# A change to a kernel

A Trainium2 kernel in Tile. Each change is traced through the code before it is run; then its result is given, and at the end why.

## The inputs

From the reference program:

~~~python
D_MODEL = 1024
BATCH = 1
SEQ = 256
DEPTH = 2
GRID_W = 64
NA_HEADS = 8
NA_HEAD_DIM = 64
NA_WIDTH = NA_HEADS * NA_HEAD_DIM
NA_KH = 8
NA_KW = 16
NA_QB = 16
NA_KB = NA_QB + NA_KW
NA_NCB = GRID_W // NA_QB
HY_WIDTH = D_MODEL - NA_WIDTH
D_MIX = NA_WIDTH + HY_WIDTH
SHORT_CONV = 3
FILTER_EMB = 33
FILTER_ORDER = 64
DECAY_TARGET = 1e-2
FAST_DECAY_PCT = 0.3
SLOW_DECAY_PCT = 1.5
MAX_DECAY = math.log(DECAY_TARGET) / FAST_DECAY_PCT
MIN_DECAY = math.log(DECAY_TARGET) / SLOW_DECAY_PCT
D_FF = 2816
PLE_DIM = 256
EPS = 1e-6
kernel_name = 'hybrid_na_hyena_macaron_block'
_drawn_inputs = setup_inputs
def setup_inputs(seed: int = 0) -> dict:
    key = jax.random.key(seed)
    ks = iter(jax.random.split(key, 40))
    def nrm(shape, scale):
        return jax.random.normal(next(ks), shape, jnp.float32) * scale
    def gain(shape):
        return 1.0 + nrm(shape, 0.02)
    D = DEPTH
    return {
        'x': nrm((BATCH, SEQ, D_MODEL), 1.0),
        'p': nrm((DEPTH, BATCH, SEQ, PLE_DIM), 1.0),
        'g_ffa': gain((D, D_MODEL)),
        'w_ffa_gate': nrm((D, D_MODEL, D_FF), D_MODEL ** -0.5),
        'w_ffa_up': nrm((D, D_MODEL, D_FF), D_MODEL ** -0.5),
        'w_ffa_down': nrm((D, D_FF, D_MODEL), D_FF ** -0.5),
        'g_mix': gain((D, D_MODEL)),
        'w_in': nrm((D, D_MODEL, 3 * NA_WIDTH + 3 * HY_WIDTH), D_MODEL ** -0.5),
        'na_rpb': nrm((D, NA_HEADS, 2 * NA_KH - 1, 2 * NA_KW - 1), 0.02),
        'w_sc': nrm((D, SHORT_CONV, 3 * HY_WIDTH), SHORT_CONV ** -0.5),
        'b_sc': nrm((D, 3 * HY_WIDTH), 0.02),
        'w_f1': nrm((D, FILTER_EMB, FILTER_ORDER), FILTER_EMB ** -0.5),
        'b_f1': nrm((D, FILTER_ORDER), 0.02),
        'w_f2': nrm((D, FILTER_ORDER, FILTER_ORDER), FILTER_ORDER ** -0.5),
        'b_f2': nrm((D, FILTER_ORDER), 0.02),
        'w_f3': nrm((D, FILTER_ORDER, FILTER_ORDER), FILTER_ORDER ** -0.5),
        'b_f3': nrm((D, FILTER_ORDER), 0.02),
        'w_f4': nrm((D, FILTER_ORDER, 2 * HY_WIDTH), FILTER_ORDER ** -0.5),
        'filt_freq': gain((D, FILTER_ORDER)),
        'hy_bias': nrm((D, HY_WIDTH), 1.0),
        'g_out': gain((D, D_MIX)),
        'w_out': nrm((D, D_MIX, D_MODEL), D_MIX ** -0.5),
        'g_ffb': gain((D, D_MODEL)),
        'w_ffb_gate': nrm((D, D_MODEL, D_FF), D_MODEL ** -0.5),
        'w_ffb_up': nrm((D, D_MODEL, D_FF), D_MODEL ** -0.5),
        'w_ffb_down': nrm((D, D_FF, D_MODEL), D_FF ** -0.5),
        'g_ple': gain((D, D_MODEL)),
        'w_ple_gate': nrm((D, D_MODEL, D_MODEL), D_MODEL ** -0.5),
        'w_ple_proj': nrm((D, PLE_DIM, D_MODEL), PLE_DIM ** -0.5),
        'g_final': gain((D_MODEL,)),
    }
def setup_inputs(seed=0):
    import zlib
    import numpy as np
    out = dict(_drawn_inputs(seed))
    spreads = {}
    factors = {'g_ffa': 3.857,
     'na_rpb': 5.227,
     'b_f1': 8.0,
     'b_f2': 8.0,
     'b_f3': 8.0,
     'filt_freq': 8.0,
     'g_out': 9.646,
     'g_ffb': 7.36,
     'g_ple': 64.0,
     'g_final': 8.604}
    for name, (base, spread) in spreads.items():
        noise = np.random.default_rng([zlib.crc32(name.encode()), seed]).standard_normal(out[name].shape)
        drawn = base * np.exp(spread * noise) if base else spread * noise
        out[name] = __import__('jax').numpy.asarray(drawn.astype(out[name].dtype))
    for name, factor in factors.items():
        out[name] = (out[name] * factor).astype(out[name].dtype)
    return out
~~~

## The kernel

This version passes the check below. Lines that stand in the diff are not repeated here, as marked.

~~~python
import math
from contextlib import ExitStack
import numpy as np
import concourse.bass as bass
import concourse.tile as tile
from concourse import mybir
from concourse.masks import make_identity
from concourse._compat import with_exitstack
F32 = mybir.dt.float32
F32R = mybir.dt.float32r
I32 = mybir.dt.int32
AF = mybir.ActivationFunctionType
ALU = mybir.AluOpType
AX = mybir.AxisListType
P = 128
T = 256
D = 1024
DEPTH = 2
KD = D // P
DFF = 2816
NF = DFF // P
NH = 8
# ... lines 23 to 28 stand in the diff
PIECES = 2 * NF + 2 * 11 + 12 + 4 + 4 + 1
INV2PI = float(np.float32(1.0 / (2.0 * math.pi)))
MAGIC = 12582912.0
C1 = 6.28125
C2 = float(np.float32(round((2.0 * math.pi - C1) * 2**20) / 2**20))
C3 = float(np.float32(2.0 * math.pi - C1 - C2))
PI_LO = 3.1415925
@with_exitstack
def hybrid_trunk(ctx: ExitStack, tc: tile.TileContext, w, xT, pT, rpb, small, wf, zT, dft, idft, decay, out):
    nc = tc.nc
# ... lines 39 to 51 stand in the diff
        return f"{s}{uid[0]}"
    def bank():
        return psp.tile([P, 512], F32, tag="ps", name=nm("ps"))
    def t2(dt=F32, s="t"):
        return k2.tile([P, 512], dt, tag="k2", name=nm(s))
    def t1(dt=F32, s="s"):
        return k1.tile([P, T], dt, tag="k1", name=nm(s))
    def v2(ap):
        return ap.rearrange("p (a b) -> p a b", a=2)
    def f(ap):
        return ap.bitcast(F32)
    def mm3(o, lh, ll, rh, rl, start, stop):
        PE.matmul(o, lh, rh, start=start, stop=False)
        PE.matmul(o, lh, rl, start=False, stop=False)
        PE.matmul(o, ll, rh, start=False, stop=stop)
    def split(src, h, l):
# ... lines 68 to 112 stand in the diff
        def next(self):
            if self.at % 16 == 0:
                self.cur = piece()
            h, l = self.cur[self.at % 16 // HALF]
# ... lines 117 to 194 stand in the diff
            V.tensor_mul(a, s, gu[:, T:])
# ... lines 196 to 203 stand in the diff
            for k in range(NF):
                wh, wl = ws.next()
# ... lines 206 to 247 stand in the diff
            a = t1()
            V.tensor_scalar(a, ps, col(i, C_BF + n), col(i, C_FREQ), op0=ALU.add, op1=ALU.mult)
            q = t1()
            V.tensor_scalar(q, a, INV2PI, MAGIC, op0=ALU.mult, op1=ALU.add)
            V.tensor_scalar(q, q, -MAGIC, None, op0=ALU.add)
            for cc in (C1, C2, C3):
                V.scalar_tensor_tensor(a, q, -cc, a, op0=ALU.mult, op1=ALU.add)
            V.tensor_scalar(a, a, PI_LO, -PI_LO, op0=ALU.min, op1=ALU.max)
            y = t1()
# ... lines 257 to 313 stand in the diff
            for k in range(4):
                c = 4 * half + k
                h, l = got[k // 2]
                h = h[:, (k % 2) * 4 : (k % 2) * 4 + 4].rearrange("p a b -> p (a b)")
                l = l[:, (k % 2) * 4 : (k % 2) * 4 + 4].rearrange("p a b -> p (a b)")
# ... lines 319 to 349 stand in the diff
            split(q[:, T:], kh, kl)
            qh, ql = t2(F32R), t2(F32R)
            G.memset(f(qh), 0.0)
            G.memset(f(ql), 0.0)
            for par in range(2):
                rs, cs = slice(64 * par, 64 * par + 64), slice(T * par, T * par + T)
                split(q[rs, :T], qh[rs, cs], ql[rs, cs])
# ... lines 357 to 371 stand in the diff
                mm3(b[:, tt * T : (tt + 1) * T], qh[:, qs], ql[:, qs], kh, kl, True, True)
            s = t2()
            V.scalar_tensor_tensor(v2(s), v2(b), 0.125, bias, op0=ALU.mult, op1=ALU.add)
            mx = sp.tile([P, 2], F32, tag="mx", name=nm("mx"))
            V.tensor_reduce(mx, v2(s), axis=AX.X, op=ALU.max, negate=True)
            e = t2()
            su = sp.tile([P, 2], F32, tag="su", name=nm("su"))
            for tt in range(2):
                cs = slice(tt * T, (tt + 1) * T)
                S.activation(e[:, cs], s[:, cs], AF.Exp, bias=mx[:, tt : tt + 1], accum_out=su[:, tt : tt + 1])
            ri = sp.tile([P, 2], F32, tag="ri", name=nm("ri"))
# ... lines 383 to 389 stand in the diff
            for kt in range(2):
                for tt in range(2):
                    PE.transpose(
                        b[:, kt * T + tt * P : kt * T + (tt + 1) * P],
                        e[:, tt * T + kt * P : tt * T + (kt + 1) * P],
                        ident,
                    )
            h, l = t2(F32R), t2(F32R)
# ... lines 398 to 404 stand in the diff
            for par in range(2):
                for kt in range(2):
                    cs = slice((pair % 2) * 256 + par * P, (pair % 2) * 256 + (par + 1) * P)
                    ks = slice(kt * T, (kt + 1) * T)
# ... lines 409 to 435 stand in the diff
                    y[:, : T - 1], uu[:, 1:], col(i, C_SC + 24 + ch), y[:, : T - 1], op0=ALU.mult, op1=ALU.add
# ... lines 437 to 478 stand in the diff
            for m in (a, 2 + a):
                b = bank()
                for tt in range(2):
# ... lines 482 to 511 stand in the diff
            for n, m in enumerate((0, 2, 1, 3)):
                cs = slice(c * P, (c + 1) * P)
                mm3(ps, yf[m][0][:, cs], yf[m][1][:, cs], idft_h[:, m], idft_l[:, m], n == 0, n == 3)
# ... lines 515 to 523 stand in the diff
        ph, pl = t2(F32R), t2(F32R)
        split(pr, ph, pl)
        wp = Tiles()
        pps = []
        for c in range(0, KD, 2):
            b = bank()
            for j in range(2):
                for k in range(2):
                    wh, wl = wp.next()
                    ks = slice(k * T, (k + 1) * T)
                    mm3(b[:, j * T : (j + 1) * T], wh, wl, ph[:, ks], pl[:, ks], k == 0, k == 1)
# ... lines 535 to 548 stand in the diff
            S.activation(s, g, AF.Sigmoid)
# ... lines 550 to 572 stand in the diff
        nc.sync.dma_start(out[c], o)
# ... lines 574 to 596 stand in the diff
    fw = (fb[None, :] * wv[:, None]).astype(np.float32)
    zT = np.zeros((P, T), np.float32)
    zT[:33] = np.concatenate([tl[:, None], np.cos(fw), -np.sin(fw)], axis=1).T
    deltas = np.abs(np.linspace(math.log(1e-2) / 1.5, math.log(1e-2) / 0.3, HY, dtype=np.float32))
# ... lines 601 to 613 stand in the diff
def _weights(a):
    out = np.empty((DEPTH * PIECES * 16, P, P), np.float32)
    at = 0
    def put(t):
        nonlocal at
        t = t.reshape(-1, P, P)
        out[at : at + len(t)] = t
        at += len(t)
    def swiglu(i, s):
        g, u = _tiles(a[f"w_ff{s}_gate"][i]), _tiles(a[f"w_ff{s}_up"][i])
        put(np.stack([g, u], axis=1))
        put(_tiles(a[f"w_ff{s}_down"][i]))
    for i in range(DEPTH):
# ... lines 627 to 634 stand in the diff
        put(wo[:, 4:])
        swiglu(i, "b")
        put(_tiles(a["w_ple_proj"][i]))
        put(_tiles(a["w_ple_gate"][i]))
    assert at == len(out)
    return np.ascontiguousarray(out.reshape(-1, 16, P, P).transpose(0, 2, 1, 3)).reshape(-1, P, 16 * P)
def _layout(a):
    small = np.zeros((P, DEPTH * NCOL + 8), np.float32)
    def cols(v):
        return v.reshape(-1, P).T
    for i in range(DEPTH):
        b = i * NCOL
        for c, name in ((C_FFA, "g_ffa"), (C_MIX, "g_mix"), (C_OUT, "g_out"), (C_FFB, "g_ffb"), (C_PLE, "g_ple")):
            small[:, b + c : b + c + 8] = cols(a[name][i])
        for j in range(3):
            small[:, b + C_SC + 12 * j : b + C_SC + 12 * (j + 1)] = cols(a["w_sc"][i, j])
        small[:, b + C_BSC : b + C_BSC + 12] = cols(a["b_sc"][i])
        small[:, b + C_HYB : b + C_HYB + 4] = cols(a["hy_bias"][i])
        for j, name in enumerate(("b_f1", "b_f2", "b_f3", "filt_freq")):
            small[:64, b + C_BF + j] = a[name][i]
    small[:, DEPTH * NCOL :] = cols(a["g_final"])
    wf = np.zeros((DEPTH, P, 3 * P + 2 * HY), np.float32)
    for i in range(DEPTH):
        wf[i, :33, 0:64] = a["w_f1"][i]
        wf[i, :64, P : P + 64] = a["w_f2"][i]
        wf[i, :64, 2 * P : 2 * P + 64] = a["w_f3"][i]
# ... lines 661 to 667 stand in the diff
        "xT": a["x"][0].T.reshape(KD, P, T),
        "pT": a["p"][:, 0].transpose(0, 2, 1),
        "rpb": rpb,
        "small": small,
        "wf": wf,
        "zT": zT,
        "dft": dft,
        "idft": idft,
        "decay": decay,
    }
def kernel(**inputs):
    import concourse.bacc as bacc
    from concourse.bass_utils import run_bass_kernel_spmd
    arrays = {k: np.ascontiguousarray(v) for k, v in _layout({k: np.asarray(v) for k, v in inputs.items()}).items()}
    nc = bacc.Bacc("TRN2", target_bir_lowering=False, num_devices=1)
    args = [
        nc.dram_tensor(f"in_{k}", list(v.shape), mybir.dt.from_np(v.dtype), kind="ExternalInput").ap()
        for k, v in arrays.items()
    ]
    args.append(nc.dram_tensor("out_T", [KD, P, T], F32, kind="ExternalOutput").ap())
    with tile.TileContext(nc) as tc:
        hybrid_trunk(tc, *args)
    r = run_bass_kernel_spmd(nc, [{f"in_{k}": v for k, v in arrays.items()}], core_ids=[0])
    return np.ascontiguousarray(r.results[0]["out_T"].reshape(D, T).T).reshape(1, T, D)
~~~

## The check

Each version is built for the chip and then run in the instruction-level simulator with its race detector on. The run must end, and the outputs must be finite and agree with the reference within bounds. A version can fail by a data race, a semaphore race, a deadlock, NaN or inf, wrong values, a read of memory that it has not written, or a refusal by the build. The simulator fills memory that was never written with NaN and refuses most reads of bytes that still belong to an earlier tile. Tile gives a tile its slot at its first write; tiles of one tag take their slots in the order in which the code first writes them, while other ready work may be reordered; a deadlock over slots is found when the kernel is built.

## Change 1, to the kernel above

~~~diff
--- before.py
+++ after.py
@@ -23,6 +23,7 @@
 HY = 512
 EPS = 1e-6
 HALF = 8
+ORDERED = set()
 C_FFA, C_MIX, C_OUT, C_FFB, C_PLE = 0, 8, 16, 24, 32
 C_SC, C_BSC, C_HYB, C_BF, C_FREQ = 40, 76, 88, 92, 95
 NCOL = 96
@@ -39,13 +40,15 @@
     V, S, G, PE = nc.vector, nc.scalar, nc.gpsimd, nc.tensor
     cp = ctx.enter_context(tc.tile_pool(name="const", bufs=1))
     rawp = ctx.enter_context(tc.tile_pool(name="raw", bufs=3))
-    whp = ctx.enter_context(tc.tile_pool(name="wh", bufs=5))
-    wlp = ctx.enter_context(tc.tile_pool(name="wl", bufs=5))
-    k2 = ctx.enter_context(tc.tile_pool(name="k2", bufs=28))
-    k1 = ctx.enter_context(tc.tile_pool(name="k1", bufs=16))
+    whp = ctx.enter_context(tc.tile_pool(name="wh", bufs=6))
+    wlp = ctx.enter_context(tc.tile_pool(name="wl", bufs=6))
+    k2 = ctx.enter_context(tc.tile_pool(name="k2", bufs=36))
+    k1 = ctx.enter_context(tc.tile_pool(name="k1", bufs=18))
     sp = ctx.enter_context(tc.tile_pool(name="small", bufs=8))
     bp = ctx.enter_context(tc.tile_pool(name="bias", bufs=2))
     psp = ctx.enter_context(tc.tile_pool(name="ps", bufs=8, space=bass.MemoryType.PSUM))
+    if ORDERED:
+        ctx.enter_context(tc.manual_schedule(engines=ORDERED))
     uid = [0]
     def nm(s):
         uid[0] += 1
@@ -68,45 +71,60 @@
         S.copy(h, src)
         V.tensor_sub(l, src, f(h))
     sm = cp.tile([P, DEPTH * NCOL + 8], F32, name="sm")
-    nc.sync.dma_start(sm, small)
     x = [cp.tile([P, T], F32, name=f"x{c}") for c in range(KD)]
-    for c in range(KD):
-        nc.sync.dma_start(x[c], xT[c])
     def col(i, c):
         return sm[:, i * NCOL + c : i * NCOL + c + 1]
-    ident = cp.tile([P, P], F32, name="ident")
-    make_identity(nc, ident)
     onesf = cp.tile([P, P], F32, name="onesf")
     V.memset(onesf, 1.0)
     ones = cp.tile([P, P], F32R, name="ones")
     V.tensor_copy(ones, onesf)
-    xgh = [cp.tile([P, T], F32R, name=f"xgh{c}") for c in range(KD)]
-    xgl = [cp.tile([P, T], F32R, name=f"xgl{c}") for c in range(KD)]
+    warm = sp.tile([P, 2], F32, tag="warm", name="warm")
+    S.activation(warm, onesf[:, 0:2], AF.Silu)
+    ident = cp.tile([P, P], F32, name="ident")
+    make_identity(nc, ident)
     rb = cp.tile([P, T], F32, name="rb")
     acc = cp.tile([P, T], F32, name="acc")
     dft_h = cp.tile([P, 2, 512], F32R, name="dft_h")
     dft_l = cp.tile([P, 2, 512], F32R, name="dft_l")
     idft_h = cp.tile([P, 4, T], F32R, name="idft_h")
     idft_l = cp.tile([P, 4, T], F32R, name="idft_l")
-    spec = [[cp.tile([P, 512], F32, name=f"spec{i}_{m}") for m in range(5)] for i in range(DEPTH)]
+    spec = [cp.tile([P, 512], F32, name=f"spec{m}") for m in range(4)]
     class Stream:
         n = 0
-    def piece():
+        halves = 0
+        pool_every = 0
+    def low(l, src, h):
+        Stream.halves += 1
+        e = G if Stream.pool_every and Stream.halves % Stream.pool_every == 0 else V
+        e.tensor_sub(l, src, f(h))
+    def load():
         raw = rawp.tile([P, 16, P], F32, tag="raw", name=nm("raw"))
         src = w[Stream.n].rearrange("p (a b) -> p a b", b=P)
-        if Stream.n < 2:
+        if Stream.n == 0:
+            nc.sync.dma_start(sm, small)
+            for q in range(4):
+                nc.sync.dma_start(raw[:, 4 * q : 4 * q + 4], src[:, 4 * q : 4 * q + 4])
+                for c in ((0, 1, 2), (3, 4, 5, 6, 7), (), ())[q]:
+                    nc.sync.dma_start(x[c], xT[c])
+        elif Stream.n == 1:
             nc.sync.dma_start(raw[:, :HALF], src[:, :HALF])
             nc.sync.dma_start(raw[:, HALF:], src[:, HALF:])
         else:
             nc.sync.dma_start(raw, src)
         Stream.n += 1
-        got = []
-        for hf in range(2):
-            h = whp.tile([P, HALF, P], F32R, tag="wh", name=nm("wh"))
-            l = wlp.tile([P, HALF, P], F32R, tag="wl", name=nm("wl"))
-            split(raw[:, hf * HALF : (hf + 1) * HALF], h, l)
-            got.append((h, l))
-        return got
+        return raw
+    def parted(raw, hf, step):
+        h = whp.tile([P, HALF, P], F32R, tag="wh", name=nm("wh"))
+        l = wlp.tile([P, HALF, P], F32R, tag="wl", name=nm("wl"))
+        for a in range(0, HALF, step):
+            src = raw[:, hf * HALF + a : hf * HALF + a + step]
+            S.copy(h[:, a : a + step], src)
+            low(l[:, a : a + step], src, h[:, a : a + step])
+        return h, l
+    def piece():
+        first = Stream.n == 0
+        raw = load()
+        return [parted(raw, hf, 4 if first else HALF) for hf in range(2)]
     class Tiles:
         def __init__(self):
             self.at, self.cur = 0, None
@@ -117,78 +135,87 @@
             j = self.at % HALF
             self.at += 1
             return h[:, j], l[:, j]
-    def square_into(dst, src, first):
-        if first:
-            G.tensor_mul(dst, src, src)
+    sumsq = []
+    scaled = []
+    def inputs():
+        xs = list(scaled)
+        scaled.clear()
+        return [t[:, :T] for t in xs], [t[:, T:] for t in xs]
+    def square_into(c):
+        if c == 0:
+            G.tensor_mul(acc, x[0], x[0])
+            sumsq.clear()
+            return
+        q = t1(s="q")
+        S.activation(q, x[c], AF.Square)
+        if c < KD - 1:
+            G.tensor_add(acc, acc, q)
         else:
-            q = t1(s="q")
-            S.activation(q, src, AF.Square)
-            G.tensor_add(dst, dst, q)
+            sumsq.extend([acc, q])
     def prep(i, cg, c):
         g = col(i, cg + c)
-        S.activation(xgh[c], x[c], AF.Copy, scale=g)
-        V.scalar_tensor_tensor(xgl[c], x[c], g, f(xgh[c]), op0=ALU.mult, op1=ALU.subtract)
-        square_into(acc, x[c], c == 0)
-    def rsqrt(dst, v, tmp):
-        b = tmp(I32)
+        hl = t2(F32R, "xg")
+        S.activation(hl[:, :T], x[c], AF.Copy, scale=g)
+        V.scalar_tensor_tensor(hl[:, T:], x[c], g, f(hl[:, :T]), op0=ALU.mult, op1=ALU.subtract)
+        scaled.append(hl)
+        square_into(c)
+    def rsqrt(v):
+        def tmp(dt=F32):
+            return sp.tile([P, 2], dt, tag="rt", name=nm("rt"), bufs=12)
+        b, y, hv = tmp(I32), tmp(I32), tmp()
         V.tensor_scalar(b, v.bitcast(I32), 1, None, op0=ALU.logical_shift_right)
-        y = tmp(I32)
         V.tensor_scalar(y, b, -1.0, float(0x5F3759DF), op0=ALU.mult, op1=ALU.add)
+        V.tensor_scalar(hv, v, -0.5, None, op0=ALU.mult)
         y = y.bitcast(F32)
-        hv = tmp(F32)
-        V.tensor_scalar(hv, v, -0.5, None, op0=ALU.mult)
         for it in range(3):
-            q = tmp(F32)
+            q, r, o = tmp(), tmp(), tmp()
             V.tensor_tensor(q, y, y, op=ALU.mult)
-            r = tmp(F32)
             V.tensor_tensor(r, q, hv, op=ALU.mult)
-            o = dst if it == 2 else tmp(F32)
             V.scalar_tensor_tensor(o, r, 1.5, y, op0=ALU.add, op1=ALU.mult)
             y = o
-    def sums(a):
-        ah, al = t1(F32R), t1(F32R)
-        split(a, ah, al)
-        return ah, al
-    def rstd(dst, a, n, want_col=False):
-        ah, al = sums(a)
-        ps = bank()
-        PE.matmul(ps[:, :T], ones, ah, start=True, stop=False)
-        PE.matmul(ps[:, :T], ones, al, start=False, stop=True)
-        v = t1()
-        V.tensor_scalar(v, ps[:, :T], 1.0 / n, EPS, op0=ALU.mult, op1=ALU.add)
-        rsqrt(dst, v, lambda dt: t1(dt))
-        if want_col:
-            pc = bank()
-            rc = sp.tile([P, 4], F32, tag="rc", name=nm("rc"))
-            for tt in range(2):
-                o = pc[:, 2 * tt : 2 * tt + 2]
-                PE.matmul(o, ah[:, tt * P : (tt + 1) * P], ones[:, 0:2], start=True, stop=False)
-                PE.matmul(o, al[:, tt * P : (tt + 1) * P], ones[:, 0:2], start=False, stop=True)
-            vc = sp.tile([P, 4], F32, tag="vc", name=nm("vc"))
-            V.tensor_scalar(vc, pc[:, :4], 1.0 / n, EPS, op0=ALU.mult, op1=ALU.add)
-            rsqrt(rc, vc, lambda dt: sp.tile([P, 4], dt, tag="rt", name=nm("rt"), bufs=12))
-            return rc
+        return y
+    def stat(parts, n):
+        pc = bank()
+        for tt in range(2):
+            for j, a in enumerate(parts):
+                PE.matmul(
+                    pc[:, tt : tt + 1],
+                    a[:, tt * P : (tt + 1) * P],
+                    onesf[:, 0:1],
+                    start=j == 0,
+                    stop=j == len(parts) - 1,
+                )
+        v = sp.tile([P, 2], F32, tag="v", name=nm("v"))
+        V.tensor_scalar(v, pc[:, :2], 1.0 / n, EPS, op0=ALU.mult, op1=ALU.add)
+        r = rsqrt(v)
+        rh = sp.tile([P, 2], F32R, tag="rh", name=nm("rh"))
+        rl = sp.tile([P, 2], F32, tag="rl", name=nm("rl"))
+        V.tensor_copy(rh, r)
+        V.tensor_sub(rl, r, f(rh))
+        dh, dl = t1(F32R), t1(F32R)
+        for tt in range(2):
+            ts = slice(tt * P, (tt + 1) * P)
+            V.tensor_scalar(dh[:, ts], ident, f(rh[:, tt : tt + 1]), None, op0=ALU.mult)
+            S.activation(dl[:, ts], ident, AF.Copy, scale=rl[:, tt : tt + 1])
+        return r, dh, dl
+    def spread(dst, st):
+        ps = bank()[:, :T]
+        PE.matmul(ps, ones, st[1], start=True, stop=False)
+        PE.matmul(ps, ones, st[2], start=False, stop=True)
+        S.copy(dst, ps)
     def rb2():
         return rb.unsqueeze(1).to_broadcast([P, 2, T])
-    def ffn(i, cg_next, i_next):
+    def ffn(i, cg_next, i_next, aside):
         act = []
+        xgh, xgl = inputs()
         ws = Tiles()
-        for ff in range(NF):
-            if ff < 2:
-                pg, pu = bank()[:, :T], bank()[:, :T]
-            else:
-                b = bank()
-                pg, pu = b[:, :T], b[:, T:]
-            for o in (pg, pu):
-                for c in range(KD):
-                    wh, wl = ws.next()
-                    mm3(o, wh, wl, xgh[c], xgl[c], c == 0, c == KD - 1)
+        def gated(pg, pu, joint):
             gu = t2(s="gu")
-            if ff < 2:
+            if joint is None:
                 V.tensor_mul(gu[:, :T], pg, rb)
                 V.tensor_mul(gu[:, T:], pu, rb)
             else:
-                V.tensor_tensor(v2(gu), v2(b), rb2(), op=ALU.mult)
+                V.tensor_tensor(v2(gu), v2(joint), rb2(), op=ALU.mult)
             s = t1()
             S.activation(s, gu[:, :T], AF.Silu)
             a = t1()
@@ -196,8 +223,31 @@
             hl = t2(F32R, "act")
             split(a, hl[:, :T], hl[:, T:])
             act.append(hl)
-            if ff in at_ffn.get(i, {}):
-                at_ffn[i][ff]()
+            next(aside, None)
+        heads = [bank()[:, :T] for _ in range(4)]
+        late = []
+        for o in heads:
+            for c in range(KD):
+                wh, wl = ws.next()
+                if c < KD - 1:
+                    mm3(o, wh, wl, xgh[c], xgl[c], c == 0, False)
+                else:
+                    late.append((wh, wl))
+        for o, (wh, wl) in zip(heads, late):
+            mm3(o, wh, wl, xgh[KD - 1], xgl[KD - 1], False, True)
+        st = stat(sumsq, D)
+        for ff in range(2, NF):
+            b = bank()
+            for o in (b[:, :T], b[:, T:]):
+                for c in range(KD):
+                    wh, wl = ws.next()
+                    mm3(o, wh, wl, xgh[c], xgl[c], c == 0, c == KD - 1)
+                if st:
+                    spread(rb, st)
+                    st = None
+                    gated(heads[0], heads[1], None)
+                    gated(heads[2], heads[3], None)
+            gated(None, None, b)
         ws = Tiles()
         for c in range(KD):
             ps = bank()[:, :T]
@@ -206,42 +256,18 @@
                 mm3(ps, wh, wl, act[k][:, :T], act[k][:, T:], k == 0, k == NF - 1)
             V.scalar_tensor_tensor(x[c], ps, 0.5, x[c], op0=ALU.mult, op1=ALU.add)
             prep(i_next, cg_next, c)
-        rstd_next[0] = True
-    rstd_next = [False]
-    at_ffn = {}
-    fstate = {}
-    def filter_consts():
-        zr, zh, zl = t1(), t1(F32R), t1(F32R)
+            next(aside, None)
+    def filter_steps(i):
+        zr, r = t1(), t2()
         nc.sync.dma_start(zr, zT)
+        nc.sync.dma_start(r[:, : 3 * P], wf[i, :, : 3 * P])
+        yield
+        zh, zl = t1(F32R), t1(F32R)
         split(zr, zh, zl)
-        fstate["z"] = (zh, zl)
-        for tt in range(2):
-            r = t2()
-            nc.sync.dma_start(r, dft[tt, :, :512])
-            split(r, dft_h[:, tt], dft_l[:, tt])
-        ex = []
-        for tt in range(2):
-            r, h, l = t2(), t2(F32R), t2(F32R)
-            nc.sync.dma_start(r[:, :T], dft[tt, :, 512:])
-            split(r[:, :T], h[:, :T], l[:, :T])
-            ex.append((h, l))
-        fstate["ex"] = ex
-        for m in range(2):
-            r = t2()
-            nc.sync.dma_start(v2(r), idft[2 * m : 2 * m + 2].rearrange("m p t -> p m t"))
-            split(v2(r), idft_h[:, 2 * m : 2 * m + 2], idft_l[:, 2 * m : 2 * m + 2])
-        dec = []
-        for tt in range(2):
-            r = t2(s="dec")
-            nc.sync.dma_start(r, decay[tt])
-            dec.append(r)
-        fstate["dec"] = dec
-    def filter_layer(i):
-        r = t2()
-        nc.sync.dma_start(r[:, : 3 * P], wf[i, :, : 3 * P])
         wh, wl = t2(F32R), t2(F32R)
         split(r[:, : 3 * P], wh[:, : 3 * P], wl[:, : 3 * P])
-        h, l = fstate["z"]
+        h, l = zh, zl
+        yield
         for n in range(3):
             ps = bank()[:, :T]
             mm3(ps, wh[:, n * P : (n + 1) * P], wl[:, n * P : (n + 1) * P], h, l, True, True)
@@ -257,57 +283,86 @@
             S.activation(y, a, AF.Sin)
             h, l = t1(F32R), t1(F32R)
             split(y, h, l)
+            if n == 0 and i == 0:
+                fr = []
+                for tt in range(2):
+                    r = t2()
+                    nc.sync.dma_start(r, dft[tt])
+                    fr.append(r)
+            if n == 1 and i == 0:
+                for tt in range(2):
+                    split(fr[tt], dft_h[:, tt], dft_l[:, tt])
+            if n == 1:
+                w4r, dec = [], []
+                for d in range(2):
+                    r = t2()
+                    nc.sync.dma_start(r, wf[i, :, 3 * P + 512 * d : 3 * P + 512 * (d + 1)])
+                    w4r.append(r)
+                    r = t2(s="dec")
+                    nc.sync.dma_start(r, decay[d])
+                    dec.append(r)
+            yield
         w4 = []
-        for d in range(2):
-            r, a, b = t2(), t2(F32R), t2(F32R)
-            nc.sync.dma_start(r, wf[i, :, 3 * P + 512 * d : 3 * P + 512 * (d + 1)])
+        for r in w4r:
+            a, b = t2(F32R), t2(F32R)
             split(r, a, b)
             w4.append((a, b))
+        yield
         parts = []
+        total = bank()
         for tt in range(2):
             fb = []
             for d in range(2):
                 ps = bank()
                 mm3(ps, h[:, tt * P : (tt + 1) * P], l[:, tt * P : (tt + 1) * P], *w4[d], True, True)
                 q = t2()
-                V.tensor_mul(q, ps, fstate["dec"][tt])
+                V.tensor_mul(q, ps, dec[tt])
                 fb.append(q)
             if tt == 0:
                 V.tensor_add(fb[0][0:1], fb[0][0:1], fb[1][0:1])
                 V.memset(fb[1][0:1], 0.0)
             e, o = t2(), t2()
-            V.tensor_add(e, fb[0], fb[1])
-            V.tensor_sub(o, fb[0], fb[1])
+            G.tensor_add(e, fb[0], fb[1])
+            G.tensor_sub(o, fb[0], fb[1])
+            yield
             eh, el, oh, ol = t2(F32R), t2(F32R), t2(F32R), t2(F32R)
             split(e, eh, el)
             split(o, oh, ol)
             parts.append((eh, el, oh, ol))
-            q0, q1 = t2(), t2()
-            S.activation(q0, e, AF.Abs)
-            S.activation(q1, o, AF.Abs)
-            m = t2()
-            V.tensor_max(m, q0, q1)
+            S.activation(e, e, AF.Abs)
+            S.activation(o, o, AF.Abs)
+            V.tensor_max(e, e, o)
             mh, ml = t2(F32R), t2(F32R)
-            split(m, mh, ml)
-            if tt == 0:
-                ps1 = bank()
-            PE.matmul(ps1, ones, mh, start=tt == 0, stop=False)
-            PE.matmul(ps1, ones, ml, start=False, stop=tt == 1)
+            split(e, mh, ml)
+            yield
+            PE.matmul(total, ones, mh, start=tt == 0, stop=False)
+            PE.matmul(total, ones, ml, start=False, stop=tt == 1)
         rn = t2()
-        V.reciprocal(rn, ps1)
-        for m in range(5):
+        V.reciprocal(rn, total)
+        for m in range(4):
             ps = bank()
             for tt in range(2):
-                eh, el, oh, ol = parts[tt]
-                if m in (0, 1, 3):
-                    lh, ll = dft_h[:, tt, m * P : (m + 1) * P], dft_l[:, tt, m * P : (m + 1) * P]
-                else:
-                    j = 0 if m == 4 else P
-                    lh, ll = (a[:, j : j + P] for a in fstate["ex"][tt])
-                rh, rl = (oh, ol) if m in (2, 3) else (eh, el)
+                lh, ll = dft_h[:, tt, m * P : (m + 1) * P], dft_l[:, tt, m * P : (m + 1) * P]
+                rh, rl = parts[tt][2 * (m // 2) : 2 * (m // 2) + 2]
                 mm3(ps, lh, ll, rh, rl, tt == 0, tt == 1)
-            V.tensor_mul(spec[i][m], ps, rn)
+            V.tensor_mul(spec[m], ps, rn)
+            yield
+        if i == 0:
+            for m in range(2):
+                r = t2()
+                nc.sync.dma_start(v2(r), idft[2 * m : 2 * m + 2].rearrange("m p t -> p m t"))
+                yield
+                split(v2(r), idft_h[:, 2 * m : 2 * m + 2], idft_l[:, 2 * m : 2 * m + 2])
     def mixer(i):
+        xgh, xgl = inputs()
+        ws = Tiles()
+        def columns():
+            b = bank()
+            for o in (b[:, :T], b[:, T:]):
+                for c in range(KD):
+                    wh, wl = ws.next()
+                    mm3(o, wh, wl, xgh[c], xgl[c], c == 0, c == KD - 1)
+            return b
         vps = [bank(), bank()]
         for half in range(2):
             got = piece()
@@ -319,31 +374,25 @@
                 for tt in range(2):
                     ts = slice(tt * P, (tt + 1) * P)
                     mm3(vps[tt], xgh[c][:, ts], xgl[c][:, ts], h, l, c == 0, c == KD - 1)
-        rc = rstd(rb, acc, D, True)
         vh, vl = [], []
-        for tt in range(2):
-            vf = t2()
-            V.tensor_scalar(vf, vps[tt], rc[:, 2 * tt : 2 * tt + 1], None, op0=ALU.mult)
-            vh.append([])
-            vl.append([])
-            for pp in range(2):
-                h, l = t2(F32R, "vh"), t2(F32R, "vl")
-                G.memset(f(h), 0.0)
-                G.memset(f(l), 0.0)
-                src = vf[:, pp * 256 : (pp + 1) * 256].rearrange("p (a b c) -> p a b c", a=2, b=2)
-                hv, lv = v2(h), v2(l)
-                for par in range(2):
-                    cs = slice(par * 192, par * 192 + 64)
-                    split(src[:, :, par], hv[:, :, cs], lv[:, :, cs])
-                vh[tt].append(h)
-                vl[tt].append(l)
-        ws = Tiles()
-        def qk():
-            b = bank()
-            for o in (b[:, :T], b[:, T:]):
-                for c in range(KD):
-                    wh, wl = ws.next()
-                    mm3(o, wh, wl, xgh[c], xgl[c], c == 0, c == KD - 1)
+        def values(rc):
+            for tt in range(2):
+                vf = t2()
+                V.tensor_scalar(vf, vps[tt], rc[:, tt : tt + 1], None, op0=ALU.mult)
+                vh.append([])
+                vl.append([])
+                for pp in range(2):
+                    h, l = t2(F32R, "vh"), t2(F32R, "vl")
+                    G.memset(f(h), 0.0)
+                    G.memset(f(l), 0.0)
+                    src = vf[:, pp * 256 : (pp + 1) * 256].rearrange("p (a b c) -> p a b c", a=2, b=2)
+                    hv, lv = v2(h), v2(l)
+                    for par in range(2):
+                        cs = slice(par * 192, par * 192 + 64)
+                        split(src[:, :, par], hv[:, :, cs], lv[:, :, cs])
+                    vh[tt].append(h)
+                    vl[tt].append(l)
+        def qk(b):
             q = t2()
             V.tensor_tensor(v2(q), v2(b), rb2(), op=ALU.mult)
             kh, kl = t1(F32R), t1(F32R)
@@ -357,15 +406,8 @@
             return qh, ql, kh, kl
         def softmax(pair, par, st):
             qh, ql, kh, kl = st
-            h = 2 * pair + par
             bias = bp.tile([P, 2, T], F32, tag="bias", name=nm("bias"))
-            for tt in range(2):
-                for rr in range(2):
-                    r = 2 * tt + rr
-                    nc.sync.dma_start(
-                        bias[64 * rr : 64 * rr + 64, tt].rearrange("p (a b) -> p a b", a=4),
-                        rpb[i, :, h, 3 - r : 7 - r],
-                    )
+            nc.sync.dma_start(bias, rpb[i, 2 * pair + par])
             b = bank()
             for tt in range(2):
                 qs = slice(T * par + tt * P, T * par + (tt + 1) * P)
@@ -383,7 +425,7 @@
             V.reciprocal(ri, su)
             for tt in range(2):
                 cs = slice(tt * T, (tt + 1) * T)
-                V.tensor_scalar(e[:, cs], e[:, cs], ri[:, tt : tt + 1], None, op0=ALU.mult)
+                S.activation(e[:, cs], e[:, cs], AF.Copy, scale=ri[:, tt : tt + 1])
             return e
         def transposed(e):
             b = bank()
@@ -398,7 +440,7 @@
             split(b, h, l)
             return h, l
         nacc = t1(s="nacc")
-        yna = []
+        yna, yhy = [], []
         def attend(pair, pts):
             ps = bank()[:, :T]
             n = 0
@@ -409,27 +451,28 @@
                     ph, pl = pts[par]
                     mm3(ps, vh[kt][pair // 2][:, cs], vl[kt][pair // 2][:, cs], ph[:, ks], pl[:, ks], n == 0, n == 3)
                     n += 1
-            head_norm(ps, nacc, pair == 0, pair, yna)
-        def head_norm(src, ac, first, c, into):
+            return head_norm(ps, nacc, pair, yna)
+        def head_norm(src, ac, c, into):
             hl = t2(F32R, "y")
             g = col(i, C_OUT + c + (4 if into is yhy else 0))
             S.activation(hl[:, :T], src, AF.Copy, scale=g)
             V.scalar_tensor_tensor(hl[:, T:], src, g, f(hl[:, :T]), op0=ALU.mult, op1=ALU.subtract)
             into.append(hl)
-            if first:
+            if c == 0:
                 S.activation(ac, src, AF.Square)
             else:
                 q = t1()
                 S.activation(q, src, AF.Square)
-                G.tensor_add(ac, ac, q)
-        def conv(b, n, chans):
+                if c < 3:
+                    G.tensor_add(ac, ac, q)
+            return [ac, q] if c == 3 else None
+        def conv(b, chans):
             u = t2()
-            if n == 2:
-                V.tensor_tensor(v2(u), v2(b), rb2(), op=ALU.mult)
+            V.tensor_tensor(v2(u), v2(b), rb2(), op=ALU.mult)
             res = []
             for j, ch in enumerate(chans):
                 uu = u[:, j * T : (j + 1) * T]
-                y = t1()
+                y = t1(s="cv")
                 S.activation(y, uu, AF.Identity, scale=col(i, C_SC + 12 + ch), bias=col(i, C_BSC + ch))
                 V.scalar_tensor_tensor(y[:, 1:], uu[:, : T - 1], col(i, C_SC + ch), y[:, 1:], op0=ALU.mult, op1=ALU.add)
                 V.scalar_tensor_tensor(
@@ -437,42 +480,39 @@
                 )
                 res.append(y)
             return res
-        def hyena_in(chans):
-            b = bank()
-            for o in (b[:, :T], b[:, T:]):
-                for c in range(KD):
-                    wh, wl = ws.next()
-                    mm3(o, wh, wl, xgh[c], xgl[c], c == 0, c == KD - 1)
-            return conv(b, 2, chans)
-        yhy = []
         u = []
-        def gated(c):
-            hv, x1 = hyena_in((8 + c, 4 + c))
+        def gated(c, b):
+            hv, x1 = conv(b, (8 + c, 4 + c))
             t = t1(s="u")
             G.tensor_mul(t, hv, x1)
             u.append(t)
-        st = [qk()]
-        es = {}
+        x0 = []
+        st = stat(sumsq, D)
+        b = columns()
+        spread(rb, st)
+        heads = qk(b)
+        gated(0, columns())
+        values(st[0])
         for pair in range(4):
+            es = [softmax(pair, par, heads) for par in range(2)]
             if pair < 3:
-                st.append(qk())
-            es[pair] = [softmax(pair, par, st[pair]) for par in range(2)]
-            if pair:
-                attend(pair - 1, [transposed(e) for e in es.pop(pair - 1)])
-        gated(0)
-        attend(3, [transposed(e) for e in es.pop(3)])
-        rna, rhy = t1(s="rna"), t1(s="rhy")
-        rstd(rna, nacc, HY)
-        for c in range(1, 4):
-            gated(c)
-        uT = []
-        for tt in range(2):
-            b = bank()
-            for c in range(4):
-                PE.transpose(b[:, c * P : (c + 1) * P], u[c][:, tt * P : (tt + 1) * P], ident)
-            h, l = t2(F32R), t2(F32R)
-            split(b, h, l)
-            uT.append((h, l))
+                heads = qk(columns())
+            else:
+                x0 += conv(columns(), (0, 1))
+            pts = [transposed(e) for e in es]
+            if pair < 3:
+                gated(pair + 1, columns())
+            else:
+                uT = []
+                for tt in range(2):
+                    b = bank()
+                    for c in range(4):
+                        PE.transpose(b[:, c * P : (c + 1) * P], u[c][:, tt * P : (tt + 1) * P], ident)
+                    h, l = t2(F32R), t2(F32R)
+                    split(b, h, l)
+                    uT.append((h, l))
+                x0 += conv(columns(), (2, 3))
+            nparts = attend(pair, pts)
         yf = [None] * 4
         for a in range(2):
             ps = []
@@ -482,30 +522,33 @@
                     cs = slice(m * P, (m + 1) * P)
                     mm3(b, dft_h[:, tt, cs], dft_l[:, tt, cs], *uT[tt], tt == 0, tt == 1)
                 ps.append(b)
-            kre, kim = spec[i][a], spec[i][2 + a]
-            kre2 = spec[i][4] if a == 0 else kre
-            for m, (k0, k1_, op) in ((a, (kre, kim, ALU.subtract)), (2 + a, (kim, kre2, ALU.add))):
+            if a == 0:
+                st = stat(nparts, HY)
+            kre, kim = spec[a], spec[2 + a]
+            for m, (k0, k1_, op) in ((a, (kre, kim, ALU.subtract)), (2 + a, (kim, kre, ALU.add))):
                 p0, p1 = t2(), t2()
                 V.tensor_mul(p0, ps[0], k0)
                 V.tensor_mul(p1, ps[1], k1_)
-                V.tensor_tensor(p0, p0, p1, op=op)
+                G.tensor_tensor(p0, p0, p1, op=op)
                 h, l = t2(F32R), t2(F32R)
                 split(p0, h, l)
                 yf[m] = (h, l)
-        x0 = hyena_in((0, 1)) + hyena_in((2, 3))
-        def project(parts, r, last):
-            wo = Tiles()
-            for c in range(KD):
+        rna, rhy = t1(s="rna"), t1(s="rhy")
+        spread(rna, st)
+        def project(wo, chunks, parts, r, last):
+            for c in chunks:
                 ps = bank()[:, :T]
                 for k in range(4):
                     wh, wl = wo.next()
                     mm3(ps, wh, wl, parts[k][:, :T], parts[k][:, T:], k == 0, k == 3)
-                t = t1()
-                V.tensor_mul(t, ps, r)
-                V.tensor_add(x[c], x[c], t)
-                if last:
-                    prep(i, C_FFB, c)
-        project(yna, rna, False)
+                yield c, ps
+        def add(c, ps, r, e):
+            t = t1()
+            V.tensor_mul(t, ps, r)
+            e.tensor_add(x[c], x[c], t)
+        wo = Tiles()
+        for c, ps in project(wo, range(6), yna, rna, False):
+            add(c, ps, rna, G)
         hacc = t1(s="hacc")
         for c in range(4):
             ps = bank()[:, :T]
@@ -515,9 +558,22 @@
             y = t1()
             V.scalar_tensor_tensor(y, u[c], col(i, C_HYB + c), ps, op0=ALU.mult, op1=ALU.add)
             V.tensor_mul(y, y, x0[c])
-            head_norm(y, hacc, c == 0, c, yhy)
-        rstd(rhy, hacc, HY)
-        project(yhy, rhy, True)
+            hparts = head_norm(y, hacc, c, yhy)
+        for c, ps in project(wo, range(6, 8), yna, rna, False):
+            add(c, ps, rna, G)
+        wo = Tiles()
+        wait = []
+        for c, ps in project(wo, range(8), yhy, rhy, True):
+            wait.append((c, ps))
+            if c == 1:
+                st = stat(hparts, HY)
+            if c == 3:
+                spread(rhy, st)
+            if c >= 3:
+                for cc, pp in wait:
+                    add(cc, pp, rhy, V)
+                    prep(i, C_FFB, cc)
+                wait = []
     def ple(i, last):
         pr = t2()
         nc.sync.dma_start(v2(pr), pT[i].rearrange("(a p) t -> p a t", p=P))
@@ -535,14 +591,10 @@
             t = t2()
             S.copy(t, b)
             pps.append(t)
+        xgh, xgl = inputs()
         ws = Tiles()
-        for c in range(KD):
-            ps = bank()[:, :T]
-            for k in range(KD):
-                wh, wl = ws.next()
-                mm3(ps, wh, wl, xgh[k], xgl[k], k == 0, k == KD - 1)
-            if c == 0:
-                rstd(rb, acc, D)
+        st = stat(sumsq, D)
+        def update(c, ps):
             g = t1()
             V.tensor_mul(g, ps, rb)
             s = t1()
@@ -550,23 +602,39 @@
             V.tensor_mul(s, s, pps[c // 2][:, (c % 2) * T : (c % 2 + 1) * T])
             V.tensor_add(x[c], x[c], s)
             if last:
-                square_into(acc, x[c], c == 0)
+                square_into(c)
+            else:
+                prep(i + 1, C_FFA, c)
+        wait = []
+        for c in range(KD):
+            ps = bank()[:, :T]
+            for k in range(KD):
+                wh, wl = ws.next()
+                mm3(ps, wh, wl, xgh[k], xgl[k], k == 0, k == KD - 1)
+            wait.append((c, ps))
+            if c == 0:
+                spread(rb, st)
+            if c >= 1:
+                for cc in wait:
+                    update(*cc)
+                wait = []
+    aside = filter_steps(0)
     for c in range(KD):
         prep(0, C_FFA, c)
     for i in range(DEPTH):
-        rstd(rb, acc, D)
-        if i == 0:
-            at_ffn[0] = {3: filter_consts, 4: lambda: filter_layer(0), 10: lambda: filter_layer(1)}
-        ffn(i, C_MIX, i)
-        at_ffn.clear()
+        Stream.pool_every = 0
+        ffn(i, C_MIX, i, aside)
+        for _ in aside:
+            pass
+        Stream.pool_every = 3
         mixer(i)
-        rstd(rb, acc, D)
-        ffn(i, C_PLE, i)
+        Stream.pool_every = 0
+        ffn(i, C_PLE, i, iter(()))
         ple(i, i == DEPTH - 1)
         if i < DEPTH - 1:
-            for c in range(KD):
-                prep(i + 1, C_FFA, c)
-    rstd(rb, acc, D)
+            aside = filter_steps(i + 1)
+    st = stat(sumsq, D)
+    spread(rb, st)
     for c in range(KD):
         o = t1(s="o")
         V.scalar_tensor_tensor(o, x[c], sm[:, DEPTH * NCOL + c : DEPTH * NCOL + c + 1], rb, op0=ALU.mult, op1=ALU.mult)
@@ -574,23 +642,10 @@
     assert Stream.n == DEPTH * PIECES
 def _constants():
     n = 2 * T
-    t = np.arange(T, dtype=np.float64)
-    fr = np.arange(T + 1, dtype=np.float64)
-    ang = 2.0 * np.pi * np.outer(t, fr) / n
+    ang = 2.0 * np.pi * (np.outer(np.arange(T), 2 * np.arange(T) + 1) % (2 * n)) / (2 * n)
     re, im = np.cos(ang), -np.sin(ang)
-    im_n = im[:, :T].copy()
-    im_n[:, 0] = re[:, T]
-    im_z = im[:, :P].copy()
-    im_z[:, 0] = 0.0
-    re_n = re[:, :P].copy()
-    re_n[:, 0] = re[:, T]
-    dft = np.concatenate([re[:, :T], im_n, re_n, im_z], axis=1).reshape(2, P, 768).astype(np.float32)
-    wt = np.full(T, 2.0)
-    wt[0] = 1.0
-    back_re = wt[:, None] * re[:, :T].T / n
-    back_im = 2.0 * im[:, :T].T / n
-    back_im[0] = re[:, T] / n
-    idft = np.concatenate([back_re, back_im], axis=0).reshape(4, P, T).astype(np.float32)
+    dft = np.concatenate([re, im], axis=1).reshape(2, P, 512).astype(np.float32)
+    idft = (np.concatenate([re.T, im.T], axis=0) * (2.0 / n)).reshape(4, P, T).astype(np.float32)
     tl = np.linspace(0.0, 1.0, T, dtype=np.float32)
     wv = (np.float32(2.0 * math.pi) * np.arange(T, dtype=np.float32) / np.float32(T)).astype(np.float32)
     fb = np.linspace(1e-4, 15.0, 16, dtype=np.float32)
@@ -601,13 +656,11 @@
     decay = np.exp(-tl[:, None] * deltas[None, :]).astype(np.float32).reshape(2, P, HY)
     return dft, idft, zT, decay
 def _rpb_index():
-    qc = np.arange(64)[:, None, None]
-    dr = np.arange(-3, 4)[None, :, None]
-    kc = np.arange(64)[None, None, :]
-    lo = np.clip(qc - 8, 0, 48)
-    ok = (kc >= lo) & (kc < lo + 16) & (dr == dr)
-    at = (dr + 7) * 31 + np.clip(kc - qc + 15, 0, 30)
-    return np.where(ok, at, 15 * 31)
+    r, c = np.arange(T) // 64, np.arange(T) % 64
+    lo = np.clip(c - 8, 0, 48)[:, None]
+    ok = (c[None] >= lo) & (c[None] < lo + 16)
+    at = (r[None] - r[:, None] + 7) * 31 + np.clip(c[None] - c[:, None] + 15, 0, 30)
+    return np.where(ok, at, 15 * 31).reshape(2, P, T).transpose(1, 0, 2)
 def _tiles(wm):
     k, m = wm.shape
     return wm.reshape(k // P, P, m // P, P).transpose(2, 0, 1, 3)
@@ -627,8 +680,11 @@
         swiglu(i, "a")
         win = _tiles(a["w_in"][i])
         put(win[8:12].transpose(1, 0, 2, 3))
-        put(np.stack([win[0:4], win[4:8]], axis=1))
-        put(np.stack([win[20:24], win[16:20]], axis=1))
+        for j in range(4):
+            put(win[j])
+            put(win[4 + j])
+            put(win[20 + j])
+            put(win[16 + j])
         put(win[12:16])
         wo = _tiles(a["w_out"][i])
         put(wo[:, :4])
@@ -661,7 +717,7 @@
         wf[i, :64, 3 * P :] = a["w_f4"][i]
     padded = np.full((DEPTH, NH, 15 * 31 + 1), -1e30, np.float32)
     padded[:, :, :-1] = a["na_rpb"].reshape(DEPTH, NH, 15 * 31)
-    rpb = padded[:, :, _rpb_index()].transpose(0, 2, 1, 3, 4)
+    rpb = padded[:, :, _rpb_index()]
     dft, idft, zT, decay = _constants()
     return {
         "w": _weights(a),
~~~

### Trace

1. The hunks, in order.
- `ORDERED = set()` is added, and an optional `manual_schedule` hangs on it.
- Pools: wh and wl go from 5 to 6, k2 from 28 to 36, k1 from 16 to 18.
- The DMAs of `sm` and `x` leave the setup and go into `load()`. `xgh`/`xgl` leave the const pool, `spec` shrinks to 4 tiles, and `warm` is new.
- `piece` becomes `load`, `parted` and `low`; some low halves go to GpSimd.
- `prep` writes k2 tiles and appends them to `scaled`; `stat`/`spread` replace `rstd`.
- `ffn` holds four head banks and steps an `aside` generator, which holds the filter work.
- `mixer`, `project` and `ple` are reordered.
- The driver at the end, the DFT constants, the bias table and the weight order change.

2. `ORDERED` is an empty set, so `if ORDERED:` is false and `manual_schedule` is never entered. This is inert.

3. Does SBUF still hold? Per partition in bytes: raw 3×8192 = 24576; wh and wl 2×6×4096 = 49152; k2 36×2048 = 73728; k1 18×1024 = 18432; bias 2×2048 = 4096. Small pool: tags mx, su, ri, warm, v, rh, rl at 8×32 each plus rt at 12×32 give 2176. Const: sm 800, x 8192, onesf, ones and ident 1536, rb and acc 2048, dft 8192, idft 8192, spec 8192, which is 37152. The total is 209312. The Trainium skill's SBUF page gives about 208 KiB usable, so about 3,500 remain.

4. Can k2 run out in `ffn` with the filter woven in? There are 8 `xg` tiles and one `act` per gated step.
- First trips: after gated 1, 8+1+1 (`r`) = 10; after gated 2, 8+2+2 = 12.
- Middle: at gated 9, 8+9 plus 4 (`w4`), 1 (`dec`), 4 (`parts`) and 4 (`fb`, `e`, `o`) = 30. At gated 10, 8+10+8+2+2 = 30. At gated 14, 8+14+4+1 = 27.
- Last: 8+22 = 30, plus one `gu`.
With the two sources of a split counted, the figure stays below 36. The generator needs 17 calls, and 22+8 are made, with `for _ in aside: pass` behind them.

5. PSUM has 8 banks in one tag. In `ffn`: 4 heads, 1 for `pc`, 1 for `b`, 1 for the spread, so 7 before `gated(heads[0], heads[1], None)` frees any. `total` gets its bank only at its first matmul, after the heads are gone. In `mixer`: `vps` 2, then `pc`, `b`, the spread and the next `columns()` make 6. In the last `project`: four waiting banks, `pc` and the spread make 6. No cycle appears.

6. `stat` puts two groups in one bank: columns 0 and 1 of `pc`. The group for `tt` = 0 has its last matmul before `start` of `tt` = 1. The PSUM page of the Trainium skill says the first matmul clears bits over the bank and leaves data, so column 0 keeps its finished sum. The operands `a` and `onesf` are both F32, 128 partitions each.
`spread` sums `ones` against `ident` scaled by `rh` or `rl`; each column holds one nonzero entry, so `rb[:, t]` is the token's scale. The algebra closes.

7. Are the new GpSimd operands legal? `low` reads `raw` and `h`, both SBUF; `G.tensor_tensor(p0, p0, p1, op=op)` and `add(..., G)` use SBUF tiles, since the product from `ps` is made on `V` first. No PSUM operand reaches GpSimd.

8. Weight order: `put(win[j])`, `put(win[4 + j])`, `put(win[20 + j])`, `put(win[16 + j])` is 32 tiles per j. The consumer takes `qk` columns, then `gated(0)` with `(8 + c, 4 + c)`, then the same for pairs 0 to 2, and `win[12:16]` for x0 at pair 3. These agree.

9. Moved reads: who writes `sm` and `x` before the first read? The removed lines were `nc.sync.dma_start(sm, small)` and `nc.sync.dma_start(x[c], xT[c])` at setup. Their only new home is `load()` under `if Stream.n == 0:`. `load()` is called from `piece()`, and `piece()` from `Tiles.next` and `mixer`.
The driver runs `aside = filter_steps(0)`, which is a generator and executes nothing yet. Then comes `for c in range(KD): prep(0, C_FFA, c)`, and only after that `ffn(0, ...)`.

10. Could something call `load()` before that loop? Between the definitions and `aside = filter_steps(0)` the printed lines only define functions and classes; `warm`, `ident` and `ones` do not touch `Stream`. In `ffn`, `xgh, xgl = inputs()` takes the tiles that the preps have already appended, so the preps must be traced first; the first `ws.next()` comes after it. `Stream.n` is therefore 0 throughout the eight preps.

11. Trip c = 0: `S.activation(hl[:, :T], x[c], AF.Copy, scale=g)` reads `x[0]` and `sm[:, 0:1]`, neither of which has a writer so far. `G.tensor_mul(acc, x[0], x[0])` reads `x[0]` too. Trips 1 to 7 read `x[1]` to `x[7]` in the same way.
Could Tile's reordering move the DMA forward? Dependencies follow traced order: the DMA into `x[0]` is a write after a recorded read, so it is ordered behind the prep, not before it. Only a traced earlier write would make the read wait. So on every schedule the reads precede the DMAs.

12. Weighing. Space, slots, banks and operands close. The reads in step 11 are certain and come at the start of the kernel: `x` and `sm` are used before any byte of theirs is written. The memory holds the NaN fill, and the tiles have no first write yet at that point, so NaN in an output would be a consequence, but the read of unwritten memory is met first. The forecast is a read of memory never written.

Verdict before the run: it reads memory that it has not written, or goes out of bounds (chance of passing: 4 in 100).

### Result

The version read memory that it had not written, or went out of bounds.

~~~text
RuntimeError: Attempt to read data for sbuf tensor x0_83 (id: 7) accessed memory that's uninitialized
~~~

## Trying a fix

Steps 9 to 11 found this fault: `x0_83` is `x[0]`, read by `prep(0, C_FFA, 0)` while `load()` is still untraced. `sm` and the other `x` tiles share the slip. One `load()` ahead of the preps, its `raw` kept for the first `piece()`, mends all nine.

~~~diff
--- before.py
+++ after.py
@@ -94,4 +94,5 @@
         halves = 0
         pool_every = 0
+        ready = None
     def low(l, src, h):
         Stream.halves += 1
@@ -123,6 +124,8 @@
         return h, l
     def piece():
-        first = Stream.n == 0
-        raw = load()
+        raw, Stream.ready = Stream.ready, None
+        first = raw is not None
+        if raw is None:
+            raw = load()
         return [parted(raw, hf, 4 if first else HALF) for hf in range(2)]
     class Tiles:
@@ -619,4 +622,5 @@
                     update(*cc)
                 wait = []
+    Stream.ready = load()
     aside = filter_steps(0)
     for c in range(KD):
~~~

The DMAs into `sm` and all eight `x` tiles are now traced before the preps, so each read waits for its write. The first `piece()` takes the kept `raw` with its steps of 4, and the second meets `Stream.n == 1`, so order and final count hold. No tile is added; `raw` has three slots. The risk left is a fault the early stop hid, in the new DFT or the bounds on values. Chance of passing: 87 in 100.

The patched version passed the check.

The run confirms that the loads traced ahead of the preps end the unwritten reads, and that nothing they hid fails the check; it was not run on a chip. The patch cures the fault. It keeps the quarter-wise loading of the first `raw` among the `x` tiles, the steps of 4 and the final count, and gives up no part of the change. No pool, bank or DFT line was tested alone, so none of those is proven singly.

## Why change 1 failed

The deciding rule follows from the check, which fails most reads of memory never written: the bytes of a tile that a compute read like those in `prep` touches must be written, in traced order, before that read. In the kernel before the change, DMAs issued at setup protected these lines. By the code, a chip would be harmed as well: the first normalisation and scaled inputs would use stale SBUF bytes (not run).

The trace in hindsight. Steps 9 to 11 decided it: the only new home of the loads, the driver's order, and the eight preps ahead of the first `ws.next()`. The recount gives 209312 bytes with about 3,500 left, 17 generator calls against 30 made, and at most 31 k2 tiles at the points listed. The failing run stopped at a read of data, by its wording in the simulator, so its build had found no deadlock over slots or banks; it stopped too early to settle the values. The patched version's pass shows these closures holding in the build and simulator, since the patch leaves those lines as they are. Step 12 says that the slots close, but the steps count k2 only in `ffn` and do not count the slots of k1; for the rest only the two builds speak. Step 11 rests on Tile's dependency tracking, which the message agrees with.

To carry over. When loads are moved from setup into a lazily called helper, find the helper's first call in trace order and check that it comes before every read of the tiles it fills.
